# A change to a kernel

A Trainium2 kernel in Tile. Each change is traced through the code before it is run; then its result is given, and at the end why.

## The inputs

From the reference program:

~~~python
D_MODEL = 1024
BATCH = 1
SEQ = 512
DEPTH = 1
CHUNK = 64
HEAD_DIM = 64
N_HEADS_FOX = 8
N_HEADS_CHUNK = 8
WIDTH_FOX = N_HEADS_FOX * HEAD_DIM
WIDTH_CHUNK = N_HEADS_CHUNK * HEAD_DIM
LEFT_CHUNKS = 8
BAND_CHUNKS = LEFT_CHUNKS + 1
REL_CLIP = 128
Q_BLOCK = 128
D_FF = 2816
CONV_WIDTH = 3
LN_EPS = 1e-5
N_MOD = 6
PROJ_SIZES = (WIDTH_FOX, WIDTH_FOX, WIDTH_FOX, N_HEADS_FOX,
              WIDTH_CHUNK, WIDTH_CHUNK, WIDTH_CHUNK, D_MODEL, D_MODEL)
PROJ_COLS = sum(PROJ_SIZES)
N_META = 16
EPS = 1e-6
ATT_HEADS = 8
ATT_KV_HEADS = 2
ATT_HEAD_DIM = 64
WINDOW = 128
WINDOW_CHUNKS = WINDOW // CHUNK
GLA_HEADS = 4
GLA_DK = 64
GLA_DV = 128
GLA_GATE_RANK = 16
GLA_GATE_TEMP = 16.0
ATT_Q = ATT_HEADS * ATT_HEAD_DIM
ATT_KV = ATT_KV_HEADS * ATT_HEAD_DIM
GLA_QK = GLA_HEADS * GLA_DK
GLA_V = GLA_HEADS * GLA_DV
SPLITS = (ATT_Q, ATT_KV, ATT_KV, GLA_QK, GLA_QK, GLA_V, GLA_V, GLA_GATE_RANK, D_MODEL, D_MODEL)
_drawn_inputs = setup_inputs
def setup_inputs(seed=0):
    out = dict(first_inputs(seed))
    for name, value in second_inputs(seed + 1).items():
        if name != "x":
            out[name + "_2"] = value
    return out
def setup_inputs(seed=0):
    import zlib
    import numpy as np
    out = dict(_drawn_inputs(seed))
    spreads = {}
    factors = {'rel_bias': 4.532,
     'conv_b': 8.0,
     'b_ada': 5.327,
     'ln1_b': 4.207,
     'ln2_b': 4.463,
     'ffn1_norm_2': 5.965,
     'mix_norm_2': 4.459,
     'gla_gate_b_2': 4.647,
     'gla_out_norm_2': 23.419,
     'att_sinks_2': 64.0,
     'ffn2_norm_2': 21.76}
    for name, (base, spread) in spreads.items():
        noise = np.random.default_rng([zlib.crc32(name.encode()), seed]).standard_normal(out[name].shape)
        drawn = base * np.exp(spread * noise) if base else spread * noise
        out[name] = __import__('jax').numpy.asarray(drawn.astype(out[name].dtype))
    for name, factor in factors.items():
        out[name] = (out[name] * factor).astype(out[name].dtype)
    return out
~~~

## The kernel

This version passes the check below. Parts that the changes do not touch are left out, as marked.

~~~python
from contextlib import ExitStack
from collections import deque
import concourse.bass as bass
import concourse.tile as tile
from concourse import mybir
from concourse._compat import with_exitstack
F32 = mybir.dt.float32
F32R = mybir.dt.float32r
BF16 = mybir.dt.bfloat16
I32 = mybir.dt.int32
AF = mybir.ActivationFunctionType
ALU = mybir.AluOpType
AX = mybir.AxisListType
PSUM = bass.MemoryType.PSUM
P = 128
S = 512
D = 1024
KD = D // P
DFF = 2816
NM = 16
T2 = S + NM
# ... lines 22 to 40 left out
ROWS = {"b_f": (0, 8), "sinks": (8, 8), "ln1_g": (16, D), "ln1_b": (16 + D, D),
# ... lines 42 to 52 left out
):
    nc = tc.nc
    V, A, G, PE, SP = nc.vector, nc.scalar, nc.gpsimd, nc.tensor, nc.sync
    const = ctx.enter_context(tc.tile_pool(name="const", bufs=1))
# ... lines 57 to 59 left out
    wp = ctx.enter_context(tc.tile_pool(name="wp", bufs=1))
# ... lines 61 to 63 left out
    pp = ctx.enter_context(tc.tile_pool(name="pp", bufs=1, space=PSUM))
    ctr = [0]
    def nm(p):
        ctr[0] += 1
        return f"{p}{ctr[0]}"
    def bank(dt=F32):
        return pp.tile([P, 512], dt, name=nm("ps"), tag="ps", bufs=8)
    NACT = 56
    def act(dt=F32):
        return ap_.tile([P, SLOT], dt, name=nm("a"), tag="a", bufs=NACT)
    def tmp(dt=F32):
        return tp.tile([P, SLOT], dt, name=nm("t"), tag="t", bufs=5)
    def ptile():
        return act()
    def small(n, tag=None, bufs=4):
        return sp_.tile([P, n], F32, name=nm("s"), tag=tag or f"s{n}", bufs=bufs)
    col_sb = const.tile([P, NCOLS], F32, name="col_sb")
    ident = const.tile([P, P], F32, name="ident")
    ones = const.tile([P, P], F32, name="ones")
# ... lines 83 to 87 left out
    ident16 = const.tile([P, P], BF16, name="ident16")
    mask16 = const.tile([P, P], BF16, name="mask16")
    mhalf = const.tile([P, 4], F32, name="mhalf")
    bf_bc = const.tile([P, 8], F32, name="bf_bc")
    sink_bc = const.tile([P, 8], F32, name="sink_bc")
    glaw_sb = const.tile([33, 256], F32, name="glaw_sb")
    cond = const.tile([P, 8], F32, name="cond")
    modc = const.tile([P, 4, 8], F32, name="modc")
    metaT = const.tile([P, KD * NM], F32, name="metaT")
    meta_sb = const.tile([NM, D], F32, name="meta_sb")
    def col(name, i=0, n=1):
        o, _ = COLS[name]
        return col_sb[:, o + i:o + i + n]
    def row_bc(name, c0, n):
        o, _ = ROWS[name]
        return rows[0:1, o + c0:o + c0 + n].partition_broadcast(P)
    WQ = []
    def wadd(parts, sz, fn=None):
        WQ.append((parts, sz, fn))
    w_state = {"dma": 0, "split": 0, "use": 0, "pool": 0}
    w_raw, w_h, w_l = {}, {}, {}
# ... lines 109 to 114 stand in the diff
            t = wp.tile([P, WSZ], F32, name=nm("wr"), tag="wr", bufs=RAWB)
            for fn in WQ[i][0]:
# ... lines 117 to 123 stand in the diff
        _, n, fn = WQ[i]
        if fn is not None:
            fn(raw)
        else:
            h = wp.tile([P, WSZ], F32R, name=nm("wh"), tag="wh", bufs=HLB)
# ... lines 129 to 134 stand in the diff
        w_dma(i + 1 + RAWB)
    def w_special(n):
        while n and WQ[w_state["split"]][2] is not None:
            w_split_one()
            n -= 1
    def w_next():
        while WQ[w_state["use"]][2] is not None:
            if w_state["use"] >= w_state["split"]:
                w_split_one()
            w_state["use"] += 1
        while w_state["split"] <= w_state["use"]:
            w_split_one()
        i = w_state["use"]
        w_state["use"] += 1
        return w_h.pop(i), w_l.pop(i)
    def w_ahead(held=1):
        while w_state["split"] < len(WQ):
            ahead = sum(1 for i in range(w_state["use"], w_state["split"]) if WQ[i][2] is None)
            if ahead >= HLB - held and WQ[w_state["split"]][2] is None:
                break
            w_split_one()
    def load_kn(src, r0, nk, c0, n, k_off=0, c_off=0, stride=None):
        stride = stride or n
        def fn(t):
            dst = t[:, :].rearrange("p (a) -> p a")[:, k_off * stride:(k_off + nk) * stride]
            dst = dst.rearrange("p (k n) -> p k n", n=stride)[:, :, c_off:c_off + n]
            SP.dma_start(out=dst, in_=src[r0:r0 + nk * P, c0:c0 + n].rearrange("(k p) n -> p k n", p=P))
        return fn
    def add_cols(src, c0, n, nk=KD):
        step_ = WSZ // nk // P * P if n >= P else n
        for c in range(c0, c0 + n, step_):
            m = min(step_, c0 + n - c)
            wadd([load_kn(src, 0, nk, c, m)], nk * m)
    def add_tok(src, c0, n, nk=KD):
# ... lines 169 to 182 left out
        for _ in range(ngroups):
            for k in range(k0, k0 + nk):
                wadd([load_kn(src, k * P, 1, 0, D)], D)
    ada_raw, ada_acc = {}, {}
    def ada1_sum(kt, i, t):
        v = t[:, :1024].rearrange("p (k n) -> p k n", n=256)
        ada_raw[kt, i] = v
        for k in range(4 * i, 4 * i + 4):
            if k < PE_ADA(kt):
                continue
            if i == 0 and k < PE_ADA(kt) + 2:
                if kt not in ada_acc:
                    ada_acc[kt] = act()
                V.tensor_scalar(out=ada_acc[kt][:, (k % 2) * 256:(k % 2 + 1) * 256], in0=v[:, k % 4],
                                scalar1=cond[:, k:k + 1], scalar2=None, op0=ALU.mult)
            else:
# ... lines 199 to 206 stand in the diff
                SP.dma_start(out=t[:, :1024].rearrange("p (k a n) -> p k a n", a=2, n=P),
                             in_=w_ada1[kt, i])
            return fn
        for i in range(2):
            wadd([ld(i)], 1024, lambda t, kt=kt, i=i: ada1_sum(kt, i, t))
    for kt in range(KD):
# ... lines 213 to 215 left out
    def mod_entries(which):
        for b in range(2):
            for i in range(4):
                wadd([load_kn(w_ada, i * 256, 2, which * D + b * 512, 512)], 1024,
                     lambda t, which=which, b=b, i=i: gemv(which, b, i, t))
                MODQ.append(WQ.pop())
    def take_mod(n=1):
        for _ in range(n):
            if MODQ:
                WQ.append(MODQ.popleft())
    for which in (3, 4, 2, 5):
        mod_entries(which)
    add_cols(w_in, 768, 256)
    take_mod(2)
    add_tok(w_in, 1024, 260)
    add_tok(w_in, 1284, 260)
    for c0 in range(1544, 4104, 256):
        if 2568 <= c0 < 3080:
            add_tok(w_in, c0, 256)
        else:
            add_cols(w_in, c0, 256)
        take_mod(2)
    add_cols(w_br_fox, 0, D, 4)
    for c0 in range(4104, 5128, 256):
        add_cols(w_in, c0, 256)
        take_mod(2 if c0 < 4360 else 0)
    add_cols(w_br_chunk, 0, D, 4)
    add_down(w_out, 0, 8, 2)
    for hf in range(2):
        for m in range(HALF):
            c0 = (hf * HALF + m) * P
            add_pair(w_up, c0, w_up, DFF + c0)
            if hf == 0 and m >= 5:
                take_mod(2)
        add_down(w_down, hf * HALF * P // P, HALF, 2)
    for hf in range(2):
# ... lines 252 to 254 left out
        for c0 in range(0, D, 128):
# ... lines 256 to 258 left out
    for c0 in range(0, 2304, 256):
        add_cols(w_in2, c0, 256)
    add_cols(w_in2, 2304, 16)
    for c0 in range(2320, 3344, 256):
        add_cols(w_in2, c0, 256)
    for c0 in range(0, D, 256):
        add_att(w_br_att, c0, 256)
    for c0 in range(3344, 4368, 256):
# ... lines 267 to 269 left out
    for hf in range(2):
        for m in range(HALF):
            c0 = (hf * HALF + m) * P
            add_pair(f2_gate, c0, f2_up, c0)
        add_down(f2_down, hf * HALF, HALF, 2)
    def kview(t, nk, n):
# ... lines 276 to 298 stand in the diff
    def tm(o, h, l, xs, K, k0, t0, start, stop):
        mm3(o, lambda k: xs[0][k0 + k][:, t0:t0 + P], lambda k: xs[1][k0 + k][:, t0:t0 + P],
            lambda k: h[:, k, :], lambda k: l[:, k, :], K, start, stop)
    def split_sb(src, h, l):
        A.copy(h, src)
        V.tensor_tensor(out=l, in0=src, in1=h.bitcast(F32), op=ALU.subtract)
    def transpose(o, i, k=P):
        PE.transpose(o, i, ident[:k, :k])
# ... lines 307 to 311 left out
        V.bn_aggr(out=mv, in_=st[:, :12].rearrange("p (a b) -> p a b", b=6))
        r = small(2, "lr", 6)
        V.tensor_scalar(out=r[:, 1:2], in0=mv[:, 1:2], scalar1=LN_EPS, scalar2=None, op0=ALU.add)
# ... lines 315 to 318 left out
        V.scalar_tensor_tensor(out=r[:, 1:2], in0=mv[:, 0:1], scalar=-1.0, in1=r[:, 0:1],
                               op0=ALU.mult, op1=ALU.mult)
    def ln_apply(dst, src, rm, eng=None):
# ... lines 322 to 325 left out
        A.activation(out=dst, in_=src, func=AF.Identity, bias=r[:, 1:2], scale=r[:, 0:1])
# ... lines 327 to 340 left out
        for _ in range(3):
# ... lines 342 to 346 left out
    def mod_cols(which, bname, slot, plus):
        a = mod_acc.pop(which)
        ps = bank()
        for m in range(8):
            PE.matmul(ps[:, m:m + 1], a[m // 4][:, (m % 4) * P:(m % 4 + 1) * P], ones[:, 0:1],
# ... lines 352 to 358 stand in the diff
            SP.dma_start(out=t[:, :512], in_=row_bc(bname, i * 512, 512))
            ps = bank()
# ... lines 361 to 371 stand in the diff
            A.copy(pt[:, :nblk * P], ps[:, :nblk * P])
            pts.append(pt)
        yield
        for b in range(nblk):
            for hh in range(2):
                PE.matmul(oT[hh * 64:(hh + 1) * 64, qc:qc + P], vs[b][:, vcols[hh]:vcols[hh] + 64],
                          pts[hh][:, b * P:(b + 1) * P], start=(b == 0), stop=(b == nblk - 1))
    def pipeline(units, lag=2):
        live = []
        units = iter(units)
        more = True
        while more or live:
            u = next(units, None) if more else None
            more = more and u is not None
            if u is not None:
                live.append([0, u])
            for e in list(live):
                if e[0] in (0, lag, lag + 1):
                    if next(e[1], "end") == "end":
                        live.remove(e)
                e[0] += 1
            yield
# ... lines 394 to 400 left out
    def stack_q(dst, src, b0):
        o0 = 64 - b0
        A.copy(dst[b0:b0 + 64, :S], src[b0:b0 + 64, :S])
        V.tensor_tensor(out=dst[o0:o0 + 64, :S], in0=src[b0:b0 + 64, :S], in1=dst[b0:b0 + 64, :S].bitcast(F32),
                        op=ALU.subtract)
    def pair_units(qsrc, ksrc, vs, load_bias, out_, causal, nxt=None):
        ops = {}
        def build(j):
            kb = act(F32R)
            bs = [load_bias(2 * j + hh) for hh in range(2)]
            ops[j] = []
            yield
            for hh in range(2):
                b0, o0 = hh * 64, 64 - hh * 64
                qs, ka = act(F32R), act(F32R)
                stack_q(qs, qsrc[j], b0)
                A.copy(ka[b0:b0 + 64, :S], ksrc[j][b0:b0 + 64, :S])
# ... lines 418 to 420 left out
                ops[j].append((qs, ka, kb, bs[hh]))
                yield
        def unit(j, qi, oTs, ahead):
            w = (qi + 1) * P
            wide = max(w, 256)
            qcol = slice(qi * P, (qi + 1) * P)
            mx = small(2, "nmx", 6)
            sm = small(2, "sm", 6)
            p_ = []
# ... lines 430 to 436 stand in the diff
                    PE.matmul(s[:, w - P:w], ident16, mask16, start=False, stop=True)
                p = ptile()
                o = mx[:, hh:hh + 1]
                V.tensor_tensor_reduce(out=p[:, :w], in0=s[:, :w], in1=bias(w), scale=1.0, scalar=-3.0e38,
                                       op0=ALU.add, op1=ALU.max, accum_out=o)
                V.tensor_scalar(out=o, in0=o, scalar1=-1.0, scalar2=None, op0=ALU.mult)
                A.activation(out=p[:, :w], in_=p[:, :w], func=AF.Exp, bias=o, scale=1.0,
                             accum_out=sm[:, hh:hh + 1])
                p_.append(p)
            V.reciprocal(out=sm, in_=sm)
            for hh in range(2):
                V.tensor_scalar(out=p_[hh][:, :w], in0=p_[hh][:, :w], scalar1=sm[:, hh:hh + 1], scalar2=None,
                                op0=ALU.mult)
            if ahead and qi:
# ... lines 451 to 457 stand in the diff
        def gen():
            for j in range(4):
                oTs = []
                ahead = build(j + 1) if j < 3 else nxt() if nxt else None
                for qi in range(4):
                    yield unit(j, qi, oTs, ahead)
# ... lines 464 to 497 left out
    with tc.manual_schedule():
        xt = []
        for tt in range(4):
# ... lines 501 to 512 left out
        A.activation(out=cond, in_=col("c", 0, 8), func=AF.Silu)
        warm = bank()
        for _ in range(WARM):
            PE.matmul(warm[:, 0:P], ones, ones, start=True, stop=True)
        lr = []
        for tt in range(4):
# ... lines 519 to 523 left out
        hH, hL = {}, {}
        acc6 = [bank() for _ in range(6)]
        w6 = {}
        def shift(kt):
            av = ada_acc.pop(kt)
            psT = bank()
            for tt in range(4):
                transpose(psT[:, tt * P:(tt + 1) * P], xt[tt][kt // 4][:, (kt % 4) * P:(kt % 4 + 1) * P])
            psc = bank()
            for a in range(2):
# ... lines 534 to 570 stand in the diff
                PE.matmul(acc6[m], h[:, m * P:(m + 1) * P], hL[kt][:, :S], start=False, stop=False)
                PE.matmul(acc6[m], l[:, m * P:(m + 1) * P], hH[kt][:, :S], start=False, stop=(kt == KD - 1))
        hx = (hH, hL)
        for t, nm_ in ((bf_bc, "b_f"), (sink_bc, "sinks")):
            SP.dma_start(out=t, in_=row_bc(nm_, 0, 8))
        SP.dma_start(out=meta_sb, in_=meta)
        V.memset(glaw_sb, 0.0)
        SP.dma_start(out=glaw_sb[0:16, :], in_=glaw[0:16, :])
        SP.dma_start(out=glaw_sb[32:33, :], in_=glaw[16:17, :])
        V.tensor_copy(ident16, ident)
        G.affine_select(out=mask16, in_=zero, pattern=[[-1, P]], compare_op=ALU.is_ge, fill=NEG, base=0,
                        channel_multiplier=1)
        G.affine_select(out=tri, in_=ones, pattern=[[1, P]], compare_op=ALU.is_ge, fill=0.0, base=0,
# ... lines 584 to 591 left out
        def keep(dst, m, ps, scale):
            t = act()
            A.activation(out=t[:, :S], in_=ps, func=AF.Copy, scale=scale)
            dst[m] = t
        def tile_of(xs, t0=0, n=S):
            h, l = w_next()
            w_ahead()
            ps = bank()
# ... lines 600 to 615 stand in the diff
            keep(ka, m, acc6[4 + m], 1.0)
        for m in range(2):
            keep(ka, 2 + m, tile_of(hx), 1.0)
        va = [act() for _ in range(4)]
        fz = small(32, "fz", 1)
# ... lines 621 to 627 left out
        e_, u_, d_, q_, l_ = (small(32, f"f{i}", 1) for i in range(5))
        V.scalar_tensor_tensor(out=e_, in0=fz, scalar=-1.0, in1=fz, op0=ALU.mult, op1=ALU.max)
        A.activation(out=e_, in_=e_, func=AF.Exp, scale=-1.0)
        V.tensor_scalar(out=u_, in0=e_, scalar1=1.0, scalar2=None, op0=ALU.add)
        A.activation(out=l_, in_=u_, func=AF.Ln)
        V.tensor_scalar(out=d_, in0=u_, scalar1=-1.0, scalar2=None, op0=ALU.add)
        V.tensor_scalar(out=q_, in0=d_, scalar1=0.0, scalar2=None, op0=ALU.is_equal)
        V.tensor_scalar(out=d_, in0=d_, scalar1=1e-30, scalar2=None, op0=ALU.max)
        V.reciprocal(out=d_, in_=d_)
        V.tensor_tensor(out=d_, in0=d_, in1=e_, op=ALU.mult)
        V.tensor_tensor(out=l_, in0=l_, in1=d_, op=ALU.mult)
        V.tensor_tensor(out=q_, in0=q_, in1=e_, op=ALU.mult)
        V.tensor_tensor(out=l_, in0=l_, in1=q_, op=ALU.add)
        V.scalar_tensor_tensor(out=l_, in0=fz, scalar=0.0, in1=l_, op0=ALU.min, op1=ALU.subtract)
# ... lines 642 to 654 left out
        def chunk_bias(h):
            t = act()
            SP.dma_start(out=t[:, :S], in_=cbias[h])
            return lambda w: t[:, S - w:S]
        qc, kc, oa, oc, oaH, oaL, ocH, ocL = {}, {}, {}, {}, {}, {}, {}, {}
        vc = [None] * 4
        def mixers():
            build_c, units_c = pair_units(qc, kc, vc, chunk_bias, oc, False)
# ... lines 663 to 668 stand in the diff
        for m in range(8):
            ps = tile_of(hx)
            t = act()
            A.activation(out=t[:, :S], in_=ps, func=AF.Copy, scale=0.125 if m < 4 else 1.0)
            (qc if m < 4 else kc)[m % 4] = t
            if m == 0:
# ... lines 675 to 680 stand in the diff
            vc[tt] = act()
        def vc_evac(c0):
            def ev(tt, ps):
                A.copy(vc[tt][:, c0:c0 + 256], ps[:, :256])
            return ev
        tok_cols(256, vc_evac(0))
# ... lines 687 to 693 stand in the diff
        def gate_stage(dst, hook=None):
# ... lines 695 to 708 stand in the diff
                w_ahead()
                hv, lv = kview(h, 4, 256), kview(l, 4, 256)
                for m in range(2):
                    ps = bank()
                    fm(ps, hv, lv, m * P, xs, 4, 0, S)
                    evac(ci * 2 + m, ps)
                    if m % every == every - 1:
                        step()
# ... lines 717 to 738 stand in the diff
            lnr[n_] = [act(), act()]
            for i in range(2):
                SP.dma_start(out=lnr[n_][i][:, :512], in_=row_bc(n_, i * 512, 512))
        x1 = {}
        for tt in range(4):
# ... lines 744 to 780 left out
        def h2_evac(k, t0, ps):
# ... lines 782 to 784 left out
            t = tmp()
            A.activation(out=t[:, :256], in_=ps, func=AF.Identity, bias=modc[:, 2, k:k + 1], scale=modc[:, 3, k:k + 1])
# ... lines 787 to 789 left out
        def norm_done(chain, src, evac):
# ... lines 791 to 797 stand in the diff
            return done
# ... lines 799 to 812 left out
        def ffn_pairs(xs, ranges, evac, first=0, second_ready=None):
            if first:
# ... lines 815 to 817 left out
                for e in range(2 * first):
# ... lines 819 to 821 left out
                    c0, n, _ = ranges[0]
# ... lines 823 to 826 left out
                for e in range(2 * first):
                    w, ps = held[e]
                    c0, n, _ = ranges[1]
# ... lines 830 to 833 left out
            for m in range(first, HALF):
                pss = []
# ... lines 836 to 856 left out
        def conv_evac(hf):
            def ev(m, pss):
                ts = []
                for w in range(2):
                    ps = pss[w][-1]
                    ci = hf * HALF + m + 22 * w
                    t = tmp()
                    A.activation(out=t[:, :S], in_=ps, func=AF.Identity, bias=col("conv_b", ci), scale=col("conv_w2", ci))
                    V.scalar_tensor_tensor(out=t[:, 1:S], in0=ps[:, 0:S - 1], scalar=col("conv_w1", ci), in1=t[:, 1:S],
                                           op0=ALU.mult, op1=ALU.add)
                    V.scalar_tensor_tensor(out=t[:, 2:S], in0=ps[:, 0:S - 2], scalar=col("conv_w0", ci), in1=t[:, 2:S],
                                           op0=ALU.mult, op1=ALU.add)
                    ts.append(t)
                dH[m] = act(F32R)
                dL[m] = act(F32R)
                A.activation(out=ts[0][:, :S], in_=ts[0][:, :S], func=AF.Silu)
                mid_store(m, ts[0][:, :S], ts[1][:, :S], 0, S)
# ... lines 874 to 876 left out
        def half_done(gi, tt, ps):
            for i in range(2):
                t = tmp()
                V.tensor_tensor(out=t[:, :512], in0=ps[i], in1=g2r[i][:, :512], op=ALU.mult)
                V.scalar_tensor_tensor(out=x1[tt][i][:, :512], in0=x1[tt][i][:, :512], scalar=ALPHA,
                                       in1=t[:, :512], op0=ALU.mult, op1=ALU.add)
        tokmm((dH, dL), HALF, GRP, half_done)
        ffn_pairs((uH, uL), R1, conv_evac(1))
        hT = {}
        uH, uL = {}, {}
        ssq = act()
        def feed(k, c0, n, gname):
            a = hT[k][:, c0:c0 + n]
            A.activation(out=uH[k][:, c0:c0 + n], in_=a, func=AF.Copy, scale=col(gname, k))
            V.scalar_tensor_tensor(out=uL[k][:, c0:c0 + n], in0=a, scalar=col(gname, k),
# ... lines 892 to 894 left out
            else:
                t = tmp()
                G.tensor_tensor(out=t[:, :n], in0=a, in1=a, op=ALU.mult)
                G.tensor_tensor(out=ssq[:, c0:c0 + n], in0=ssq[:, c0:c0 + n], in1=t[:, :n], op=ALU.add)
        def hT_evac(k, t0, ps):
            if t0 == 0:
                hT[k] = act()
                uH[k] = act(F32R)
                uL[k] = act(F32R)
                if k == 0:
                    psm = bank()
                    for k_ in range(KD):
                        transpose(psm[:, k_ * NM:(k_ + 1) * NM], meta_sb[:, k_ * P:(k_ + 1) * P], NM)
                    A.copy(metaT, psm[:, :KD * NM])
                V.tensor_copy(hT[k][:, 0:NM], metaT[:, k * NM:(k + 1) * NM])
            if k % 2:
                A.activation(out=hT[k][:, NM + t0:NM + t0 + 256], in_=ps, func=AF.Identity, bias=col("ln2_b", k),
                             scale=col("ln2_g", k))
            else:
                V.tensor_scalar(out=hT[k][:, NM + t0:NM + t0 + 256], in0=ps, scalar1=col("ln2_g", k),
                                scalar2=col("ln2_b", k), op0=ALU.mult, op1=ALU.add)
# ... lines 916 to 949 left out
        def swi_evac(ranges):
            def ev(m, pss):
                if rbc[0] is None:
                    make_rbc(ranges[0][0])
                dH[m] = act(F32R)
                dL[m] = act(F32R)
                g, u = tmp(), tmp()
                for i, (c0, n, _) in enumerate(ranges):
                    for t, p in ((g, pss[0][i]), (u, pss[1][i])):
                        V.tensor_tensor(out=t[:, c0:c0 + n], in0=p, in1=rbc[0][:, c0:c0 + n], op=ALU.mult)
                lo = ranges[0][0]
                n = T2 - lo
                A.activation(out=g[:, lo:T2], in_=g[:, lo:T2], func=AF.Silu)
                mid_store(m, g[:, lo:T2], u[:, lo:T2], lo, n)
            return ev
        for hf in range(2):
# ... lines 966 to 990 left out
        hT = {}
        def proj(ncols, evac, with_meta):
            for m in range((ncols + P - 1) // P):
                h, l = w_next()
                w_ahead()
                mc = min(P, ncols)
                hv, lv = kview(h, 8, mc), kview(l, 8, mc)
                rr = R2 if with_meta else R3
                for c0, nn, _ in rr:
                    ps = bank()
                    mm3(ps[:mc, :nn], lambda k: hv[:, k, :], lambda k: lv[:, k, :],
                        lambda k: uH[k][:, c0:c0 + nn], lambda k: uL[k][:, c0:c0 + nn], KD)
                    if rbc[0] is None:
                        make_rbc(0)
                    evac(m, c0, nn, ps[:mc, :nn])
                step()
        gq, gk, gvh, sgr = [], [], [], []
        qst = {}
        def scaled(dst, dlo, mul):
            def ev(m, c0, n, ps):
                if c0 in (0, NM):
                    dst.append(act())
                o = dst[-1][:, c0 - dlo:c0 - dlo + n]
                if mul == 1.0:
                    V.tensor_tensor(out=o, in0=ps, in1=rbc[0][:, c0:c0 + n], op=ALU.mult)
                else:
                    V.scalar_tensor_tensor(out=o, in0=ps, scalar=mul, in1=rbc[0][:, c0:c0 + n],
                                           op0=ALU.mult, op1=ALU.mult)
            return ev
# ... lines 1020 to 1046 left out
        ps = bank()
        for tt in range(4):
# ... lines 1049 to 1051 left out
        ps = bank()
# ... lines 1053 to 1057 left out
        def win_units():
            def unit(pr, qt, oTs):
# ... lines 1060 to 1069 left out
                mx = small(4, "wmx")
                sm = small(4, "wsm")
                p_ = []
                for a, (i, g) in enumerate(heads):
# ... lines 1074 to 1080 stand in the diff
                    p = ptile()
                    V.tensor_tensor_reduce(out=p[:, 0:wd], in0=s[:, 0:wd], in1=wb[i, g][:, b_0:b_0 + wd],
                                           scale=1.0, scalar=sink_bc[:, hd:hd + 1], op0=ALU.add, op1=ALU.max,
                                           accum_out=mx[:, a:a + 1])
                    V.tensor_scalar(out=mx[:, a:a + 1], in0=mx[:, a:a + 1], scalar1=-1.0, scalar2=None, op0=ALU.mult)
                    A.activation(out=p[:, 0:wd], in_=p[:, 0:wd], func=AF.Exp, bias=mx[:, a:a + 1], scale=1.0,
# ... lines 1087 to 1092 left out
                V.tensor_tensor(out=sm, in0=sm, in1=se, op=ALU.add)
# ... lines 1094 to 1096 left out
                                    scalar2=None, op0=ALU.mult)
                yield
# ... lines 1099 to 1105 stand in the diff
                            transpose(ps[:, e * 256:e * 256 + 128], p_[a][:, c_p:c_p + P])
                        transpose(ps[:, e * 256 + 128:e * 256 + 256], p_[a][:, c_o:c_o + P])
                    if qt:
                        A.copy(pt[:, :512], ps)
                    else:
# ... lines 1111 to 1124 stand in the diff
                    for si, kind in enumerate(seq):
                        for g in range(2):
# ... lines 1127 to 1134 left out
                            PE.matmul(o[g * 64:(g + 1) * 64, qt * P:(qt + 1) * P], lhs, rhs,
                                      start=(si == 0), stop=(si == len(seq) - 1))
                if qt == 3:
# ... lines 1138 to 1152 stand in the diff
                ps = bank()
                if b < 2:
                    for j in range(2):
                        t0 = NM + (2 * b + j) * P
                        PE.matmul(ps[:, j * 256:(j + 1) * 256], glT[0:33, t0:t0 + P], glaw_sb, start=True, stop=True)
                else:
                    PE.matmul(ps[0:NM, 0:256], glT[0:33, 0:NM], glaw_sb, start=True, stop=True)
                z, e = act(), tmp()
                z_, e_ = z[0:rows_, :n], e[0:rows_, :n]
# ... lines 1162 to 1171 stand in the diff
                def lsv(tt):
                    c = (tt % 2) * 256 + f * P
                    return ls[tt // 2][:, c:c + P]
                ps = bank()
# ... lines 1176 to 1235 left out
            for tt in range(4):
# ... lines 1237 to 1276 left out
                yield
                ps = bank()
                for i in range(4):
# ... lines 1280 to 1292 stand in the diff
            ps = bank()
            for tt in range(4):
                transpose(ps[:, tt * P:(tt + 1) * P], gvt[m][:, NM + tt * P:NM + (tt + 1) * P])
            t = act()
            A.copy(t[:, :S], ps)
            gvh.append(t)
            ps = bank()
            transpose(ps[0:NM, 0:P], gvt[m][:, 0:NM])
            A.copy(gvm[0:NM, m * P:(m + 1) * P], ps[0:NM, 0:P])
        proj(512, scaled(gvt, 0, 1.0), True)
# ... lines 1303 to 1309 stand in the diff
        G.memset(glT[0:33, :T2], 0.0)
        G.memset(glT[32:33, :T2], 1.0)
# ... lines 1312 to 1328 stand in the diff
            hT[m] = act()
            SP.dma_start(out=hT[m][:, NM:T2], in_=hsave[m])
        uH, uL = {}, {}
        ssq = act()
# ... lines 1333 to 1339 stand in the diff
        ht = {}
# ... lines 1341 to 1372 left out
        for hf in range(2):
# ... lines 1374 to 1383 left out
def kernel(**inputs):
# ... lines 1385 to 1393 left out
    parts = {
# ... lines 1395 to 1435 left out
    for name, v in arrs:
        v = np.ascontiguousarray(v)
        arrays[f"in_{name}_dram"] = v
        args.append(nc.dram_tensor(f"in_{name}_dram", v.shape, mybir.dt.from_np(v.dtype), kind="ExternalInput").ap())
    args.append(nc.dram_tensor("out_0_dram", (1, S, D), F32, kind="ExternalOutput").ap())
# ... lines 1441 to 1444 left out
~~~

## The check

Each version is built for the chip and then run in the instruction-level simulator with its race detector on. The run must end, and the outputs must be finite and agree with the reference within bounds. A version can fail by a data race, a semaphore race, a deadlock, NaN or inf, wrong values, a read of memory that it has not written, or a refusal by the build. The simulator fills memory that was never written with NaN and refuses most reads of bytes that still belong to an earlier tile. Tile gives a tile its slot at its first write; tiles of one tag take their slots in the order in which the code first writes them, while other ready work may be reordered; a deadlock over slots is found when the kernel is built.

## Change 1, to the kernel above

~~~diff
--- before.py
+++ after.py
@@ -109,6 +109,7 @@
     RAWB, HLB = 5, 5
     WSZ = 1056
     WARM = 18
+    PACE1, PACE2 = 10200, 12000
     def w_dma(limit):
         while w_state["dma"] < min(len(WQ), limit):
             i = w_state["dma"]
@@ -117,7 +118,7 @@
                 fn(t)
             w_raw[i] = t
             w_state["dma"] += 1
-    def w_split_one():
+    def w_split_one(between=None):
         i = w_state["split"]
         w_dma(i + 1)
         raw = w_raw.pop(i)
@@ -129,6 +130,8 @@
             l = wp.tile([P, WSZ], F32R, name=nm("wl"), tag="wl", bufs=HLB)
             A.copy(h[:, :n], raw[:, :n])
             e = G if i % 4 < w_state["pool"] else V
+            if between:
+                between()
             e.tensor_tensor(out=l[:, :n], in0=raw[:, :n], in1=h[:, :n].bitcast(F32), op=ALU.subtract)
             w_h[i], w_l[i] = h, l
         w_state["split"] += 1
@@ -199,8 +202,11 @@
                 o = ada_acc[kt][:, (k % 2) * 256:(k % 2 + 1) * 256]
                 V.scalar_tensor_tensor(out=o, in0=v[:, k % 4], scalar=cond[:, k:k + 1], in1=o, op0=ALU.mult,
                                        op1=ALU.add)
+        if i:
+            o = ada_acc[kt]
+            V.tensor_tensor(out=o[:, :256], in0=o[:, :256], in1=o[:, 256:512], op=ALU.add)
     def PE_ADA(kt):
-        return 2 if kt < 1 else 1
+        return 2 if kt < 1 else 0
     def ada1_entry(kt):
         def ld(i):
             def fn(t):
@@ -276,23 +282,33 @@
         return t[:, :nk * n].rearrange("p (k n) -> p k n", n=n)
     fill = deque()
     par = []
-    def step(n=1):
-        for _ in range(n):
-            for g in list(par):
-                if next(g, "end") == "end":
-                    par.remove(g)
-            while fill:
-                if next(fill[0], "end") != "end":
-                    break
-                fill.popleft()
+    def piece():
+        for g in list(par):
+            if next(g, "end") == "end":
+                par.remove(g)
+        while fill:
+            if next(fill[0], "end") != "end":
+                break
+            fill.popleft()
+    pace = {"every": 0, "sum": 0}
+    def paced(every):
+        pace["every"], pace["sum"] = every, 0
+    def step():
+        if not pace["every"]:
+            piece()
     def drain():
         while fill or par:
-            step()
+            piece()
     def mm3(o, wH, wL, xH, xL, K, start=True, stop=True):
         for k in range(K):
             PE.matmul(o, wH(k), xH(k), start=(start and k == 0), stop=False)
             PE.matmul(o, wH(k), xL(k), start=False, stop=False)
             PE.matmul(o, wL(k), xH(k), start=False, stop=(stop and k == K - 1))
+            if pace["every"]:
+                pace["sum"] += 3 * o.shape[-1]
+                if pace["sum"] >= pace["every"]:
+                    pace["sum"] -= pace["every"]
+                    piece()
     def fm(o, h, l, c0, xs, K, t0, n, k0=0, start=True, stop=True):
         mm3(o, lambda k: h[:, k, c0:c0 + P], lambda k: l[:, k, c0:c0 + P],
             lambda k: xs[0][k0 + k][:, t0:t0 + n], lambda k: xs[1][k0 + k][:, t0:t0 + n], K, start, stop)
@@ -352,7 +368,7 @@
                       start=True, stop=True)
         V.scalar_tensor_tensor(out=modc[:, slot], in0=ps[:, 0:8], scalar=plus, in1=col(bname, 0, 8),
                                op0=ALU.add, op1=ALU.add)
-    def mod_row(which, bname):
+    def mod_row(which, bname, mul=None):
         a = mod_acc.pop(which)
         for i in range(2):
             t = tmp()
@@ -361,11 +377,17 @@
             PE.matmul(ps, ones, a[i][:, :512], start=True, stop=True)
             V.scalar_tensor_tensor(out=a[i][:, :512], in0=t[:, :512], scalar=1.0, in1=ps, op0=ALU.add,
                                    op1=ALU.add)
+            if mul:
+                V.tensor_scalar(out=a[i][:, :512], in0=a[i][:, :512], scalar1=mul, scalar2=None, op0=ALU.mult)
         return a
+    kept = {}
+    def keep_banks():
+        for k_ in "sto":
+            kept[k_] = [bank(), bank()]
     def attn_tail(oT, pair_p, nblk, vs, vcols, qc):
         pts = []
         for hh in range(2):
-            ps = bank()
+            ps = kept["t"][hh]
             for b in range(nblk):
                 transpose(ps[:, b * P:(b + 1) * P], pair_p[hh][:, b * P:(b + 1) * P])
             pt = ptile()
@@ -430,7 +452,7 @@
             for hh in range(2):
                 qs, ka, kb, bias = ops[j][hh]
                 b0 = hh * 64
-                s = bank()
+                s = kept["s"][hh]
                 PE.matmul(s[:, :wide], qs[:, qcol], ka[:, :wide], start=True, stop=False)
                 PE.matmul(s[:, :wide], qs[b0:b0 + 64, qcol], kb[b0:b0 + 64, :wide], start=False, stop=not causal)
                 if causal:
@@ -451,7 +473,7 @@
                 next(ahead)
             yield
             if qi == 0:
-                oTs.append(bank())
+                oTs.append(kept["o"][j % 2])
             yield from attn_tail(oTs[0], p_, qi + 1, vs, [(2 * j) * 64, (2 * j + 1) * 64], qi * P)
             if qi == 3:
                 o_keep(oTs[0], out_, j)
@@ -534,37 +556,37 @@
                 for k in range(PE_ADA(kt)):
                     PE.matmul(psc[:, a:a + 1], ada_raw[kt, k // 4][:, k % 4, a * P:(a + 1) * P], cond[:, k:k + 1],
                               start=(k == 0), stop=False)
-                for i in range(2):
-                    PE.matmul(psc[:, a:a + 1], av[:, i * 256 + a * P:i * 256 + (a + 1) * P], ones[:, 0:1],
-                              start=False, stop=(i == 1))
+                PE.matmul(psc[:, a:a + 1], av[:, a * P:(a + 1) * P], ones[:, 0:1], start=(PE_ADA(kt) == 0), stop=True)
             V.tensor_tensor(out=modc[:, 0, kt:kt + 1], in0=psc[:, 0:1], in1=col("b_sh1", kt), op=ALU.add)
             V.scalar_tensor_tensor(out=modc[:, 1, kt:kt + 1], in0=psc[:, 1:2], scalar=1.0, in1=col("b_sc1", kt),
                                    op0=ALU.add, op1=ALU.add)
             hf = tmp()
             A.activation(out=hf[:, :S], in_=psT, func=AF.Identity, bias=modc[:, 0, kt:kt + 1],
                          scale=modc[:, 1, kt:kt + 1])
+            hH[kt] = act(F32R)
+            A.copy(hH[kt][:, :S], hf[:, :S])
             return hf
         def parts(kt, hf):
-            hH[kt] = act(F32R)
             hL[kt] = act(F32R)
-            V.tensor_copy(hH[kt][:, :S], hf[:, :S])
             V.tensor_tensor(out=hL[kt][:, :S], in0=hf[:, :S], in1=hH[kt][:, :S].bitcast(F32), op=ALU.subtract)
         w6[0] = w_next()
-        hf = shift(0)
+        r = [shift(0)]
         w_special(1)
-        parts(0, hf)
+        parts(0, r.pop())
         w6[1] = w_next()
         for kt in range(KD):
             h, l = w6.pop(kt)
             for m in range(6):
                 if m == 1 and kt + 1 < KD:
                     w_special(2)
-                    hf = shift(kt + 1)
                     if kt + 2 < KD:
+                        w_split_one(lambda: r.append(shift(kt + 1)))
                         w6[kt + 2] = w_next()
                     else:
+                        r.append(shift(kt + 1))
+                    parts(kt + 1, r.pop())
+                    if kt + 2 == KD:
                         w_ahead(2)
-                    parts(kt + 1, hf)
                 elif m == 1:
                     w_ahead(1)
                 PE.matmul(acc6[m], h[:, m * P:(m + 1) * P], hH[kt][:, :S], start=(kt == 0), stop=False)
@@ -600,16 +622,16 @@
             fm(ps[:, :n], kview(h, 8, P), kview(l, 8, P), 0, xs, KD, t0, n)
             return ps
         def tok_cols(n, evac):
-            pss = [bank() for _ in range(4)]
-            for e in range(2):
-                h, l = w_next()
-                w_ahead()
-                for tt in range(4):
-                    tm(pss[tt][:, :n], kview(h, 4, n), kview(l, 4, n), hx, 4, 4 * e, tt * P, e == 0, e == 1)
-                    if e == 1:
-                        evac(tt, pss[tt])
-                    if tt % 2:
-                        step()
+            w = [w_next()]
+            w_ahead(1)
+            w.append(w_next())
+            w_ahead(2)
+            for tt in range(4):
+                ps = bank()
+                for e in range(2):
+                    tm(ps[:, :n], kview(w[e][0], 4, n), kview(w[e][1], 4, n), hx, 4, 4 * e, tt * P, e == 0, e == 1)
+                evac(tt, ps)
+                step()
         for m in range(4):
             keep(qa, m, acc6[m], 0.125)
         for m in range(2):
@@ -663,6 +685,7 @@
             build_f, units_f = pair_units(qa, ka, va, fox_bias, oa, True, lambda: build_c(0))
             for _ in build_f(0):
                 pass
+            keep_banks()
             yield iter(())
             yield from units_f
             yield from units_c
@@ -675,6 +698,7 @@
                 f_rows()
             elif m == 1:
                 fill.append(pipeline(mixers()))
+                paced(PACE1)
             else:
                 step()
         for tt in range(4):
@@ -687,7 +711,7 @@
         tok_cols(256, vc_evac(256))
         def ready(o, n, oH, oL):
             while n and len(o) < n:
-                step()
+                piece()
             for j in sorted(o):
                 if j not in oH:
                     o_split(o, j, oH, oL)
@@ -695,14 +719,11 @@
             for m in range(8):
                 ps = tile_of(hx)
                 t = act()
-                A.copy(t[:, :S], ps)
+                A.activation(out=t[:, :S], in_=ps, func=AF.Tanh, scale=0.5)
                 dst.append(t)
                 step()
                 if hook and m == 6:
                     hook()
-        def sigmoids(ts):
-            for t in ts:
-                A.activation(out=t[:, :S], in_=t[:, :S], func=AF.Sigmoid)
         def branch(xs, evac, every=1):
             for ci in range(4):
                 h, l = w_next()
@@ -717,22 +738,22 @@
         ga, gb = [], []
         gate_stage(ga, lambda: ready(oa, 0, oaH, oaL))
         ready(oa, 4, oaH, oaL)
-        sigmoids(ga)
         def br_first(m, ps):
-            V.tensor_tensor(out=ga[m][:, :S], in0=ps, in1=ga[m][:, :S], op=ALU.mult)
+            V.scalar_tensor_tensor(out=ga[m][:, :S], in0=ga[m][:, :S], scalar=1.0, in1=ps, op0=ALU.add, op1=ALU.mult)
         branch((oaH, oaL), br_first, 2)
         gate_stage(gb, lambda: ready(oc, 0, ocH, ocL))
         ready(oc, 4, ocH, ocL)
         drain()
-        sigmoids(gb)
+        paced(0)
+        kept.clear()
         mH, mL = {}, {}
         def br_second(m, ps):
-            V.tensor_tensor(out=gb[m][:, :S], in0=ps, in1=gb[m][:, :S], op=ALU.mult)
+            V.scalar_tensor_tensor(out=gb[m][:, :S], in0=gb[m][:, :S], scalar=1.0, in1=ps, op0=ALU.add, op1=ALU.mult)
             V.tensor_tensor(out=gb[m][:, :S], in0=gb[m][:, :S], in1=ga[m][:, :S], op=ALU.add)
             mH[m] = act(F32R)
             mL[m] = act(F32R)
             split_sb(gb[m][:, :S], mH[m][:, :S], mL[m][:, :S])
-        g1r = mod_row(2, "b_g1")
+        g1r = mod_row(2, "b_g1", 0.5)
         branch((ocH, ocL), br_second)
         lnr = {}
         for n_ in ("ln1_g", "ln1_b"):
@@ -791,7 +812,7 @@
             def done(gi, tt, ps):
                 if tt == 2:
                     while par:
-                        step()
+                        piece()
                     fill.append(flips(0, src, evac))
                 par.append(chain(tt, ps))
                 step()
@@ -1074,7 +1095,7 @@
                     hd = g * 4 + i
                     b0 = (hd % 2) * 64
                     qcol = slice(qt * P, (qt + 1) * P)
-                    s = bank()
+                    s = kept["s"][a % 2]
                     PE.matmul(s[:, 0:272], qst[hd][:, qcol], kaw[g][:, w0:w0 + 272], start=True, stop=False)
                     PE.matmul(s[:, 0:272], qst[hd][b0:b0 + 64, qcol], kbw[g][b0:b0 + 64, w0:w0 + 272],
                               start=False, stop=True)
@@ -1099,7 +1120,7 @@
                 pts = []
                 for gp in range(2):
                     pt = ptile()
-                    ps = bank()
+                    ps = kept["t"][gp]
                     for e in range(2):
                         a = gp * 2 + e
                         if qt:
@@ -1111,14 +1132,14 @@
                         A.copy(pt[:, :512].rearrange("p (e b q) -> p e b q", e=2, b=2)[:, :, 1],
                                ps.rearrange("p (e b q) -> p e b q", e=2, b=2)[:, :, 1])
                     pts.append(pt)
-                psm_ = bank()
+                psm_ = kept["t"][0]
                 for a in range(4):
                     transpose(psm_[0:NM, a * P:(a + 1) * P], p_[a][:, c_m:c_m + NM])
                 ptm = tmp()
                 V.tensor_copy(ptm[0:NM, :512], psm_[0:NM, :])
                 yield
                 if qt == 0:
-                    oTs.extend([bank(), bank()])
+                    oTs.extend(kept["o"])
                 for e in range(2):
                     o = oTs[e]
                     seq = (["p"] if qt else []) + ["o", "m"]
@@ -1138,15 +1159,18 @@
                     for e in range(2):
                         i = 2 * pr + e
                         o_keep(oTs[e], ow, i)
+            keep_banks()
             for pr in range(2):
                 oTs = []
                 for qt in range(4):
                     yield unit(pr, qt, oTs)
         ybH, ybL = {}, {}
+        gnorm = small(1, "gnorm", 1)
+        V.tensor_scalar(out=gnorm, in0=col("gla_out_norm"), scalar1=0.5, scalar2=None, op0=ALU.mult)
         gvm = act()
         glT = act()
         def gla():
-            ls = []
+            ls, es = [], []
             for b in range(3):
                 n = 512 if b < 2 else 256
                 rows_ = P if b < 2 else NM
@@ -1162,10 +1186,13 @@
                 A.copy(z_, ps[0:rows_, :n])
                 V.scalar_tensor_tensor(out=e_, in0=z_, scalar=-1.0, in1=z_, op0=ALU.mult, op1=ALU.max)
                 A.activation(out=e_, in_=e_, func=AF.Exp, scale=-1.0)
+                ls.append(z)
+                es.append((z_, e_))
+                yield
+            for z_, e_ in es:
                 A.activation(out=e_, in_=e_, func=AF.Ln, bias=1.0)
                 V.scalar_tensor_tensor(out=z_, in0=z_, scalar=0.0, in1=e_, op0=ALU.min, op1=ALU.subtract)
-                ls.append(z)
-                yield
+            yield
             qe, ke, kd, dec = [], [], [], []
             kdm = small(256, "kdm", 1)
             for f in range(2):
@@ -1280,13 +1307,14 @@
                     transpose(ps[:, i * P:(i + 1) * P], t[:, i * P:(i + 1) * P])
                 for i in range(4):
                     o = sgr[2 * (i % 2) + i // 2][:, tt * P:(tt + 1) * P]
-                    V.scalar_tensor_tensor(out=o, in0=ps[:, i * P:(i + 1) * P], scalar=col("gla_out_norm"), in1=o,
+                    V.scalar_tensor_tensor(out=o, in0=ps[:, i * P:(i + 1) * P], scalar=gnorm, in1=o,
                                            op0=ALU.mult, op1=ALU.mult)
             for hd in range(4):
                 ybH[hd] = act(F32R)
                 ybL[hd] = act(F32R)
                 split_sb(sgr[hd][:, :S], ybH[hd][:, :S], ybL[hd][:, :S])
         fill.append(pipeline(win_units(), 1))
+        paced(PACE2)
         proj(256, scaled(gk, 0, 1.0), True)
         gvt = []
         def gv_flip(m):
@@ -1303,7 +1331,9 @@
         def gr_ev(m, c0, n, ps):
             t = act()
             V.tensor_tensor(out=t[:, :S], in0=ps, in1=rbc[0][:, c0:c0 + n], op=ALU.mult)
-            A.activation(out=t[:, :S], in_=t[:, :S], func=AF.Silu)
+            e = tmp()
+            A.activation(out=e[:, :S], in_=t[:, :S], func=AF.Tanh, scale=0.5)
+            V.scalar_tensor_tensor(out=t[:, :S], in0=e[:, :S], scalar=1.0, in1=t[:, :S], op0=ALU.add, op1=ALU.mult)
             sgr.append(t)
             gv_flip(m)
         proj(512, gr_ev, False)
@@ -1312,17 +1342,25 @@
         def gl_ev(m, c0, n, ps):
             V.tensor_tensor(out=glT[0:16, c0:c0 + n], in0=ps, in1=rbc[0][0:16, c0:c0 + n], op=ALU.mult)
         proj(16, gl_ev, True)
-        fill.append(gla())
+        def gla_alone():
+            kept.clear()
+            yield from gla()
+        fill.append(gla_alone())
         ga, gb = [], []
+        def gate_ev(dst):
+            sc = scaled(dst, NM, 1.0)
+            def ev(m, c0, n, ps):
+                sc(m, c0, n, ps)
+                A.activation(out=dst[-1][:, :S], in_=dst[-1][:, :S], func=AF.Tanh, scale=0.5)
+            return ev
         for _ in range(4):
-            proj(256, scaled(ga, NM, 1.0), False)
+            proj(256, gate_ev(ga), False)
         ready(ow, 4, oH2, oL2)
-        sigmoids(ga)
         branch((oH2, oL2), br_first)
         for _ in range(4):
-            proj(256, scaled(gb, NM, 1.0), False)
+            proj(256, gate_ev(gb), False)
         drain()
-        sigmoids(gb)
+        paced(0)
         mH, mL = {}, {}
         branch((ybH, ybL), br_second)
         for m in range(KD):
@@ -1333,7 +1371,8 @@
         rbc[0] = None
         for m in range(KD):
             ps = tile_of((mH, mL))
-            V.tensor_tensor(out=hT[m][:, NM:T2], in0=ps, in1=hT[m][:, NM:T2], op=ALU.add)
+            V.scalar_tensor_tensor(out=hT[m][:, NM:T2], in0=ps, scalar=0.5, in1=hT[m][:, NM:T2], op0=ALU.mult,
+                                   op1=ALU.add)
             uH[m] = act(F32R)
             uL[m] = act(F32R)
             feed(m, NM, S, "ffn2_norm")
~~~

### Trace

**1. Hunks in order.**
- a. `PACE1, PACE2`: constants.
- b. `w_split_one(between)`: a callback between the writes of `h` and `l` (tags `wh`, `wl`).
- c. `ada1_sum` folds `o[:, 256:512]` into `o[:, :256]`; `PE_ADA` is 0 for kt ≥ 1.
- d. `piece`, `paced`, `step`: `mm3` now issues background work inside its k loop.
- e. `mod_row(mul)`; `keep_banks` takes six tiles of tag `ps` (bufs=8); `attn_tail` and `unit` use them.
- f. `shift` sums one half and writes `hH`; the kt loop is reordered.
- g. `tok_cols`: one bank per tt, two weight entries held.
- h. `keep_banks()` in `mixers`, `paced(PACE1)`, `ready` calls `piece`.
- i. Tanh gates, `(g+1)*ps`, factor 0.5 on `g1r`.
- j. Window units use kept banks.
- k. `gnorm`; `gla` defers `Ln`, holding `e` tiles of tag `t` (bufs=5).
- l. `paced(PACE2)`; `gr_ev` adds a `tmp()`; `gla_alone`, `gate_ev`; 0.5 on the `hT` residual after the mixer.

**2. Hunks c, f: is every half of `av` written?** For kt ≥ 1, i=0: k=0 and k=1 satisfy `k < PE_ADA(kt) + 2` and write halves 0 and 1; k=2..7 accumulate. For kt=0, k=0,1 go to PE and k=2,3 write the halves. The fold follows k=7. With no PE terms, `start=(PE_ADA(kt) == 0)` opens the group. For kt=0, column a=0 finishes its three matmuls before a=1 starts; the Trainium skill, "PSUM — Partial Sum Buffer", states that a start clears bits and leaves data, so column 0 survives.

**3. Hunks b, f: queue order and slots.** At kt=0, m=1, `w_special(2)` splits the two ada entries of kt+2. `w_split_one` then splits weight 2 and runs `shift(1)` inside. `split` is then one past that weight, so `w_next` skips the specials and pops it. `w_dma(i + 1 + RAWB)` is unchanged. At kt=6 the `else` runs `shift(7)`, `parts(7)`, `w_ahead(2)`; kt=7 reads `hH[7]`, `hL[7]` after both writes. Banks: six `acc6` plus `psT`, `psc` make 8, and each pair is released by its own readers. Tag `wh` holds three tiles here, of 5.

**4. Hunk g: weight slots.** After the first `w_next`, `w_ahead(1)` allows 4 ahead: 1+4 = 5. The second `w_next` leaves 3 ahead; `w_ahead(2)` breaks at 3: 2+3 = 5 = HLB. Within one bank, e=0 starts and e=1 stops; `evac` follows. The entry layout is that of the old loop.

**5. Hunks d, e, h: PSUM count in phase 1.** Six kept tiles leave two slots. The foreground between `paced(PACE1)` and `paced(0)` is `tile_of`, `tok_cols`, `branch`, each with one bank live until its evacuation. A `piece()` inside `mm3` may take the other slot, through `mod_later` in `par`, most of whose body is left out. `acc6` has been evacuated by `keep` before `mixers` starts. The earlier `tok_cols(260, …)` calls run before pacing. Interleaved matmuls go to other tiles, hence other banks, so the open group keeps its bits.

**6. Reuse of kept banks, full attention.** `s` is restarted with `start=True` over `[:, :wide]` and read over `[:, :w]` in the same stage. `kept["t"][hh]` is written over `nblk * P` and copied over the same range in one stage. With lag 2, unit n runs its three stages at ticks n, n+2, n+3. Unit 3 (j=0, qi=3) ends at tick 6 with `o_keep` on `o[0]`; unit 4 first writes `o[1]` at tick 7; unit 8 returns to `o[0]` at tick 11. The chunk units continue the alternation after j=3. Each group `b = 0..nblk-1` completes within one stage, and hh=0 and hh=1 use different quadrants. Tile orders same-tile reads and rewrites.

**7. Does pacing read `qc`, `kc`, `vc` too early?** One `tile_of` adds 8×1536 = 12288, about 1.2 pieces. Pacing starts after m=1; m=2..7 add 73728, 7 pieces. `build_c(0)` is first advanced in unit 13, about tick 14, after all of `qc`, `kc` exist. The two `tok_cols(256)` add 2×24576 = 49152, reaching 12 pieces. The first chunk unit starts near tick 17, after `vc` is complete. The `gemv` callbacks add nothing visible.

**8. Hunk j.** With lag 1, unit n runs at ticks n, n+1, n+2. Unit 3 does its PV matmuls and `o_keep` at tick 5; unit 4 first writes `kept["o"]` at tick 6. `kept["s"][a % 2]` is read before a+2 rewrites it. `kept["t"][0]` is copied to `pt` before `psm_` overwrites rows 0:16. `proj` has one bank per range, evacuated before the next; `gv_flip` uses its two banks in turn. `make_rbc` has run before window inputs were scaled. `gla_alone` starts only when the pipeline is exhausted, so `kept.clear()` strands no reader.

**9. Tag `t`, five slots.** `ptm` is written in stage 2 and read one tick later; at most two are live. `gr_ev`'s `e` is written and read at once: three of five. In `gla`, three `e` tiles stay live until the `Ln` loop. The foreground then is `gate_ev`, `br_first` and `ready`, whose `o_split` body is left out; `scaled` uses `act()`. Two slots stay free. `gla` is appended after `proj(16, gl_ev, True)`, so `glT` is written first.

**10. Window pace.** The gk, gvt, gr and gl projections add about 25000+50000+49000+12700, 11 pieces, against 10 or 11 ticks for 8 units. `ready(ow, 4, …)` forces any remainder with `piece()`. `drain()` precedes the `ybH` branch.

**11. Algebra.** 1+tanh(x/2) = 2·sigmoid(x). Both `br_first` and `br_second` double, so the merged `m` is doubled. Layer 1 halves it through `g1r`, which `mod_row` scales after adding the 1; the line consuming `g1r` is left out, and its twin `half_done` multiplies `ps[i]` by `g2r` linearly. Layer 2 halves it by `scalar=0.5`. In `gr_ev`, (tanh+1)·t = 2·silu, cancelled by `gnorm`, which is written before `gla` and has its own tag. `scaled(dst, NM, …)` is called once per m with c0 = NM, so the tanh over `[:, :S]` covers written columns once; `R3` itself is left out, but `gr_ev` writes `t[:, :S]` from one range.

**12. Legality and precision.** Each new vector instruction has at most one PSUM input; `gnorm` is an fp32 pointer scalar. `hH` now comes from `A.copy` into F32R, and `hL` takes whatever remainder is left, so the split stays exact. The skill page "ScalarE: Activation LUTs" gives tanh a 4 ULP budget. For very negative x, 1+tanh loses relative accuracy, with absolute error near 1e-7.

**13. Weighing.** No printed line yields a certain fault. The riskiest new element is the two-slot PSUM margin under `piece()` inside an open `mm3` group; `ps = bank()` moved inside the tt loop of `tok_cols` keeps the foreground at one bank, and every unit stage uses kept tiles. A slot deadlock would need an omitted body to hold two banks at once, or tag `a` to exceed 56 under the new pacing, a total that cannot be formed here. The forecast is a pass.

Verdict before the run: it passes the check (chance of passing: 62 in 100).

### Result

The version deadlocked.

~~~text
DeadlockException: Deadlock detected!
Tile a523_2830 (needed by I-2831, InstCustomDveAnt from kernel.py::462) is waiting for a slot of tag 'a' of pool 'ap' (bufs=56); all of that tag's slots are held by a102_511, a104_516, a113_565, a115_570, a119_602, a120_604, a218_1186, a231_1248, a278_1490, a294_1573, a295_1575, a296_1576, a297_1577, a298_1578, a362_2014, a363_2015, a379_2101, a392_2175, a406_2250, a422_2333, a42_239, a441_2433, a452_2498, a453_2499, a454_2501, a455_2506, a45_248, a467_2563, a468_2564, a469_2579, a470_2581, a471_2582, a472_2585, a473_2586, a474_2589, a475_2590, a476_2593, a477_2594, a488_2643, a489_2644, a490_ [cut]
Tile wr529_2855 (needed by I-2856, InstDMACopy from kernel.py::164) is waiting for a slot of tag 'wr' of pool 'wp' (bufs=5); all of that tag's slots are held by wr480_2601, wr493_2668, wr504_2733, wr505_2737, wr506_2741.
Tile ps531_2871 (needed by I-2872, InstMatmult from kernel.py::304) is waiting for a slot of tag 'ps' of pool 'pp' (bufs=8); all of that tag's slots are held by ps212_1177, ps213_1178, ps214_1179, ps215_1180, ps216_1181, ps217_1182, ps517_2797, ps530_2857.
If the tiles on a line above must be live at the same time, raise bufs= for their tag or give some of them another tag.
  line 1480, in kernel: with tile.TileContext(nc) as tc:
~~~

## Trying a fix

Tag `a`, 56 slots, is full when a `tensor_tensor_reduce` needs `p` (a523); its holder list is cut. Names and order suggest `hH`/`hL` 16, `oaH`/`oaL` 8, `ga` 8, `qc`/`kc` 4, `vc` 4, seven tiles of the second chunk `build` and likely two of `mod_acc`: 49. Probabilities and results of neighbouring units and the next biases fill the rest. VectorE waits there, so `br_first` cannot empty ps517 and ps530; ps212-ps217 are `keep_banks`, and ps531 finds no bank. The matmuls freeing an old `pt` come at the next `piece()`. In `branch` a bank spans four k steps and a piece about seven, so up to three banks precede it; `paced(PACE1)` and the kept banks set this off. A repair must keep further builds out of this branch until `oaH`/`oaL` are released.

~~~diff
--- before.py
+++ after.py
@@ -741,5 +741,7 @@
         def br_first(m, ps):
             V.scalar_tensor_tensor(out=ga[m][:, :S], in0=ga[m][:, :S], scalar=1.0, in1=ps, op0=ALU.add, op1=ALU.mult)
+        paced(3 * PACE1)
         branch((oaH, oaL), br_first, 2)
+        paced(PACE1)
         gate_stage(gb, lambda: ready(oc, 0, ocH, ocL))
         ready(oc, 4, ocH, ocL)
~~~

The branch adds 49152 columns, so a spacing of 30600 leaves one piece in it: the first unit of the second chunk pair, about 55 tiles. The next build then starts after eight `oaH`/`oaL` tiles are released. In `gate_stage` a bank spans eight k steps, so two banks reach the next piece. The delayed units now overlap more `gb` tiles, near 56 by the same count; omitted bodies could exceed it. The window phase, not reached before, may hide another fault. Chance of passing: 60 in 100.

The patched version passed the check.

The pass confirms that the repair breaks this deadlock; the tile count, which leans on left-out bodies, is not confirmed, nor was the patched version run on a chip. It cures the fault: eight tiles of tag `a` are released before the next `build`. It gives up four of five background pieces in the first `branch`. The "must" above is too strict: pieces placed after a `br_first`, as before the change, might also break the circle, but that was not run. `piece()` still runs inside `mm3` under the kept banks, so the margin rests on the tile count. Window pacing passed, so the feared second fault did not appear.

## Why change 1 failed

The Trainium skill, "PSUM — Partial Sum Buffer", states that the vector queue is strict FIFO and that matmuls keep program order. Here `tc.manual_schedule()` also fixes each engine's order in the build, so a vector write waiting for a slot holds every vector evacuation behind it, and PE frees that slot only if the free banks carry it to the next piece. The build kept that order too: PE had reached ps531 while ps517 was still held.

The kernel before the change called `step()` between tiles of this branch, after an evacuation, and pinned no banks beyond the one in `oTs`.

On a chip. The build stops while the instructions are being ordered, so no program exists and nothing reaches a chip.

The trace in hindsight. Step 13 named half of the cause and dropped it: "tag `a` to exceed 56 under the new pacing, a total that cannot be formed here". An estimate near 56 could be formed from the printed `act()` and `ptile()` calls, with one tile assumed per `o_keep` and two per `o_split`.

Step 7 stopped counting at 12 pieces. Carried on through `gate_stage(ga, …)`, the sum before the branch is 73728+49152+98304 = 221184, or 21 pieces, and the branch's 49152 puts pieces 22 to 26 inside it while `oaH`/`oaL` are live. The old `step()` calls put 23 to 26 there, each after a `br_first`.

Step 5 said "each with one bank live until its evacuation" and assumed that the evacuation always issues. With `piece()` inside `mm3`, a slot-taking vector instruction can precede the `br_first` of the open bank. The two tags were never checked together.

Step 6's ticks are one too low, since `yield iter(())` takes tick 0; the relative order holds.

To carry over. When a change re-paces interleaved background work or pins slots of a tag for a whole phase, recount the live tiles of every shared tag at the fullest phase. Then check whether the instruction that frees a slot sits behind one that waits on another nearly full tag.
